# A change to a kernel

A Trainium2 kernel in raw Bass. Each change is traced through the code before it is run; then its result is given, and at the end why.

## The inputs

From the reference program:

~~~python
D_MODEL = 2048
BATCH = 1
SEQ = 256
DEPTH = 1
N_MIXERS = 3
CHUNK = 128
A_WIDTH = D_MODEL
A_HEADS = 8
A_HEAD_DIM = A_WIDTH // A_HEADS
B_WIDTH = D_MODEL
B_GROUPS = 4
B_GROUP_DIM = B_WIDTH // B_GROUPS
POOL_WINDOWS = (2, 4, 8, 16)
C_WIDTH = D_MODEL
CONV_WIDTH = 31
N_EXPERTS = 16
N_GROUPS = 4
EXPERTS_PER_GROUP = N_EXPERTS // N_GROUPS
TOP_K = 2
D_EXPERT = D_MODEL // 2
EXPERT_BLOCK = 128
RMS_EPS = 1e-6
LN_EPS = 1e-5
kernel_name = 'hybrid_gmlp_pool_conformer_grouped_moe'
_drawn_inputs = setup_inputs
def setup_inputs(seed: int = 0) -> dict:
    key = jax.random.key(seed)
    ks = iter(jax.random.split(key, 32))
    nrm = lambda shape, scale: jax.random.normal(next(ks), shape, jnp.float32) * scale
    na, nb, nc = (len(range(m, DEPTH, N_MIXERS)) for m in range(N_MIXERS))
    out_scale = (2.0 * DEPTH) ** -0.5
    return {
        'x': nrm((BATCH, SEQ, D_MODEL), 1.0),
        'norm_mix_g': 1.0 + nrm((DEPTH, D_MODEL), 0.05),
        'norm_ffn_g': 1.0 + nrm((DEPTH, D_MODEL), 0.05),
        'final_g': 1.0 + nrm((D_MODEL,), 0.05),
        'a_w_in': nrm((na, D_MODEL, 2 * A_WIDTH), D_MODEL ** -0.5),
        'a_v_gain': 1.0 + nrm((na, A_WIDTH), 0.05),
        'a_w_s': nrm((na, A_HEADS, CHUNK, CHUNK), 0.5 * CHUNK ** -0.5),
        'a_b_s': 1.0 + nrm((na, A_HEADS, CHUNK), 0.1),
        'a_w_out': nrm((na, A_WIDTH, D_MODEL), A_WIDTH ** -0.5 * out_scale),
        'b_w_in': nrm((nb, D_MODEL, B_WIDTH), D_MODEL ** -0.5),
        'b_w_grp': nrm((nb, B_GROUPS, B_GROUP_DIM, B_GROUP_DIM), B_GROUP_DIM ** -0.5),
        'b_b_grp': nrm((nb, B_GROUPS, B_GROUP_DIM), 0.02),
        'b_scale': 1.0 + nrm((nb, B_WIDTH), 0.1),
        'b_w_out': nrm((nb, B_WIDTH, D_MODEL), B_WIDTH ** -0.5 * out_scale),
        'c_w_in': nrm((nc, D_MODEL, 2 * C_WIDTH), D_MODEL ** -0.5),
        'c_dw_w': nrm((nc, CONV_WIDTH, C_WIDTH), CONV_WIDTH ** -0.5),
        'c_dw_b': nrm((nc, C_WIDTH), 0.02),
        'c_ln_g': 1.0 + nrm((nc, C_WIDTH), 0.05),
        'c_ln_b': nrm((nc, C_WIDTH), 0.02),
        'c_w_out': nrm((nc, C_WIDTH, D_MODEL), C_WIDTH ** -0.5 * out_scale),
        'router_w': nrm((D_MODEL, N_EXPERTS), D_MODEL ** -0.5),
        'router_b': nrm((N_EXPERTS,), 0.01),
        'moe_w_gate': nrm((DEPTH, N_EXPERTS, D_MODEL, D_EXPERT), D_MODEL ** -0.5),
        'moe_w_up': nrm((DEPTH, N_EXPERTS, D_MODEL, D_EXPERT), D_MODEL ** -0.5),
        'moe_w_down': nrm((DEPTH, N_EXPERTS, D_EXPERT, D_MODEL), D_EXPERT ** -0.5 * out_scale),
    }
def setup_inputs(seed=0):
    import zlib
    import numpy as np
    out = dict(_drawn_inputs(seed))
    spreads = {}
    factors = {}
    for name, (base, spread) in spreads.items():
        noise = np.random.default_rng([zlib.crc32(name.encode()), seed]).standard_normal(out[name].shape)
        drawn = base * np.exp(spread * noise) if base else spread * noise
        out[name] = __import__('jax').numpy.asarray(drawn.astype(out[name].dtype))
    for name, factor in factors.items():
        out[name] = (out[name] * factor).astype(out[name].dtype)
    return out
~~~

## The kernel

This version passes the check below. Parts that the changes do not touch are left out, as marked.

~~~python
import concourse.bass as bass
from concourse import mybir
from contextlib import ExitStack
def hybrid_trunk_kernel(nc, x_in, norm_mix_g, norm_ffn_g, final_g, a_w_in, a_v_gain, a_w_s, a_b_s,
                        a_w_out, router_w, router_b, w_gate, w_up, w_down, out):
    f32, f32r, bf16, i32 = mybir.dt.float32, mybir.dt.float32r, mybir.dt.bfloat16, mybir.dt.int32
    ALU = mybir.AluOpType
    ACT = mybir.ActivationFunctionType
    AX = mybir.AxisListType
    P = 128
    SEQ, D = x_in.shape[1], x_in.shape[2]
    NB = SEQ // P
    KD = D // P
    HEADS, CHUNK = a_w_s.shape[1], a_w_s.shape[2]
    HD = D // HEADS
    E, F = w_gate.shape[1], w_gate.shape[3]
    GROUPS = 4
    PER_GROUP = E // GROUPS
    TOK = 64
    BANK = 512
    PIECE = 1024
    SLOTS = 10
    ITEM_DOUBLES = 12
    PLAIN = 14
    HALF = 2048
    PIECE_UNITS = KD // 2
    PIECES_IN, PIECES_OUT = 2 * D // PIECE, D // PIECE
    PIECES = PIECES_IN + PIECES_OUT
    V_PARTS = (SEQ // P) * (D // BANK)
    GU = 8
    MORE = 8
    MAX_ITEMS = E + MORE
    RMS_EPS = 1e-6
    BIG = 1e30
    TINY = 1.2e-38
    QUAD = 32
    SET_OF = [0, 1, 0, 1, 1, 0]
    FAR = 1024.0
    with ExitStack() as ctx:
        def sb(name, shape, dt=f32, at=ctx):
            return at.enter_context(nc.sbuf_tensor(name, shape, dt))
        def sem(name):
            return ctx.enter_context(nc.semaphore(name))
        x = sb("x", [P, NB, D])
        ident = sb("ident", [P, P])
# ... lines 46 to 48 left out
        eps = sb("eps", [P, 2])
        ss = sb("ss", [P, 8])
        root = sb("root", [P, 8])
        rinv = sb("rinv", [P, 8])
        rw = sb("rw", [P, KD, E])
        quarter = rw[:, :, :].rearrange("p k e -> p (k e)")
        y = sb("y", [P, 2, BANK])
        x_row = y[:, 0, :]
        squares = y[:, :, :].rearrange("p a c -> p (a c)")
        xg_a = sb("xg_a", [P, KD // 2, TOK])
# ... lines 59 to 70 left out
        before = sb("before", [P, P], bf16, at=tables)
# ... lines 72 to 99 left out
        hid = sil
        hid_t = sil[:, :].rearrange("p (f t) -> p f t", f=4)
        place = sb("place", [P, NB, 2 * TOK])
        back = sb("back", [P, SEQ])
        xg_b = sb("xg_b", [P, KD // 2, TOK])
        def xg(k):
            return xg_a[:, k, :] if k < KD // 2 else xg_b[:, k - KD // 2, :]
# ... lines 107 to 117 left out
        def raw_unit(j):
            return blocks[:, j // 2, j % 2 * HALF:(j % 2 + 1) * HALF]
# ... lines 120 to 126 left out
        acc = sb("acc", [P, NB, D])
        late_b = sb("late_b", [P, 2 * HALF])
        early_acc = acc[:, :, :].rearrange("p n d -> p (n d)")
        def act_hi(k, n=1):
            half = act_first if k < KD // 2 else act_second
            return half[:, 0, k % (KD // 2):k % (KD // 2) + n, :]
        def act_lo(k, n=1):
            half = act_first if k < KD // 2 else act_second
            return half[:, 1, k % (KD // 2):k % (KD // 2) + n, :]
        bank = [ctx.enter_context(nc.psum_tensor(f"bank{b}", [P, BANK], f32)) for b in range(8)]
# ... lines 137 to 142 left out
        gain_loaded = sem("gain_loaded")
        unit_loaded = [sem(f"unit_loaded{j}") for j in range(PIECE_UNITS)]
        double_loaded = [sem(f"double_loaded{r}") for r in range(SLOTS + 1)]
# ... lines 146 to 161 left out
        sq_v_done = sem("sq_v_done")
        roots_done = sem("roots_done")
        norm_chain = sem("norm_chain")
        rinv_ready = sem("rinv_ready")
# ... lines 166 to 176 left out
        logits_done = sem("logits_done")
# ... lines 178 to 192 left out
        gathered = sem("gathered")
        xg_ready = sem("xg_ready")
        step_done = sem("step_done")
        sil_ready = sem("sil_ready")
        hid_ready = sem("hid_ready")
        hid_transposed = sem("hid_transposed")
        hid_t_ready = sem("hid_t_ready")
        y_ready = sem("y_ready")
        last_y_half_done = sem("last_y_half_done")
        last_y_ready = sem("last_y_ready")
        place_transposed = sem("place_transposed")
        back_ready = sem("back_ready")
        scattered = sem("scattered")
        acc_added = sem("acc_added")
        out_ready = sem("out_ready")
        stored = sem("stored")
        w_in_v = a_w_in[0].rearrange("(k p) c -> p k c", p=P)
        w_out_v = a_w_out[0].rearrange("(k p) c -> p k c", p=P)
        gate_v = w_gate[0].rearrange("e (j p s) c -> p e j (s c)", p=P, s=4)
        up_v = w_up[0].rearrange("e (j p s) c -> p e j (s c)", p=P, s=4)
        down_v = w_down[0].rearrange("e (j p s) c -> p e j (s c)", p=P, s=2)
        x_v = x_in[0].rearrange("(b p) d -> p b d", p=P)
        out_v = out[0].rearrange("(b p) d -> p b d", p=P)
        HOMES = [blocks[:, 4, :], blocks[:, 5, :], blocks[:, 7, :], blocks[:, 0, :], blocks[:, 1, :], late_a[:, :],
                 blocks[:, 2, :], blocks[:, 3, :], late_b[:, :], blocks[:, 6, :], early_acc]
        def slot(r):
            return HOMES[r]
        def slot_at(q):
            return q if q <= SLOTS else (q - 1) % SLOTS
        def load_at(q):
            return 1 if q <= SLOTS else (q - 1) // SLOTS + 1
        LOOP_SLOT = [slot_at(PLAIN * ITEM_DOUBLES + w) for w in (0, 1, 2, 3, 4, 5, 0, 1, 6, 7, 8, 9)]
        LOOP_FREE = [6 - 12, 7 - 12, 4 - 12, 5 - 12, 6 - 12, 7 - 12, 0, 1, 8 - 12, 9 - 12, 10 - 12, 11 - 12]
        LAST_SLOT = [LOOP_SLOT[w] for w in (2, 3, 4, 5, 6, 7, 8, 9, 10, 11, 2, 3)]
        LAST_FREE = [2 - 12, 3 - 12, 4 - 12, 5 - 12, 6 - 12, 7 - 12, 8 - 12, 9 - 12, 10 - 12, 11 - 12, 0, 1]
        BEFORE_LOOP = [len([q for q in range(PLAIN * ITEM_DOUBLES) if slot_at(q) == r]) for r in range(SLOTS)]
        def slot_of(i, unit, last=False):
            if isinstance(i, int):
                return slot_at(i * ITEM_DOUBLES + unit)
            return (LAST_SLOT if last else LOOP_SLOT)[unit]
        def load_of(i, unit, last=False):
            r = slot_of(i, unit, last)
            if isinstance(i, int):
                return double_loaded[r], 16 * load_at(i * ITEM_DOUBLES + unit)
            if not last and unit in (6, 7):
                return loaded_again[unit - 6], i * 16 + 16 * (1 - PLAIN)
            own = 2 if last and unit >= SLOTS else 1
            return double_loaded[r], i * 16 + 16 * (BEFORE_LOOP[r] - PLAIN + own)
        final_gain = slot(LAST_SLOT[2])[:, 0:D]
        block = ctx.enter_context(nc.Block())
        @block.sync
        def _(sp):
            sp.dma_start(vec_raw[0:KD, :], norm_mix_g[0].rearrange("(k p) -> k p", p=P)).then_inc(vecs_loaded, 16)
            sp.dma_start(vec_raw[KD:KD + HEADS, :], a_b_s[0]).then_inc(vecs_loaded, 16)
            def load_x(c):
                cols = slice(c * BANK, (c + 1) * BANK)
                sp.dma_start(x[:, :, cols], x_v[:, :, cols]).then_inc(x_loaded[c], 16)
            first = 2 * P
            sp.dma_start(x[:, :, 0:first], x_v[:, :, 0:first]).then_inc(first_x_loaded, 16)
# ... lines 252 to 280 left out
            def load_double(expert, unit, r, loaded):
                if unit < GU:
                    src = (gate_v, up_v)[unit % 2][:, expert, unit // 2, :]
                else:
                    src = down_v[:, expert, unit - GU, :]
                dst = slot(r)
                if not isinstance(expert, int):
                    dst = dst.unsqueeze(1)
                sp.dma_start(dst, src).then_inc(loaded, 16)
# ... lines 290 to 307 left out
            def expert_of(i):
                return bass.ds(sp.value_load(item_expert[0:1, bass.ds(i, 1)], min_val=0, max_val=E - 1), 1)
            with sp.Fori(PLAIN, last_item) as i:
                expert = expert_of(i)
                for unit in range(ITEM_DOUBLES):
                    sp.wait_ge(step_done, i * ITEM_DOUBLES + (LOOP_FREE[unit] + 1))
                    load_double(expert, unit, slot_of(i, unit), load_of(i, unit)[0])
            expert = expert_of(last_item)
            for unit in range(ITEM_DOUBLES):
                sp.wait_ge(step_done, last_item * ITEM_DOUBLES + (LAST_FREE[unit] + 1))
                load_double(expert, unit, slot_of(last_item, unit, last=True), double_loaded[LAST_SLOT[unit]])
            sp.wait_ge(step_done, last_item * ITEM_DOUBLES + 3)
            sp.dma_start(final_gain, final_g.rearrange("(a d) -> a d", a=1).to_broadcast([P, D]))\
              .then_inc(gain_loaded, 16)
            for n in range(2 * NB):
                b, c = n // 2, n % 2 * PIECE
                sp.wait_ge(out_ready, n + 1)
                sp.dma_start(out_v[:, b, c:c + PIECE], acc[:, b, c:c + PIECE]).then_inc(stored, 16)
            sp.wait_ge(stored, 16 * 2 * NB)
        @block.gpsimd
        def _(pool):
            nc.gpsimd.memset(ident[:, :], 0.0).then_inc(pool_step, 1)
            nc.gpsimd.memset(eps[:, :], RMS_EPS).then_inc(pool_step, 1)
            pool.wait_ge(pool_step, 2)
            nc.gpsimd.affine_select(out=ident[:, :], in_=ident[:, :], compare_op=ALU.not_equal, fill=1.0,
                                    base=0, pattern=[[-1, P]], channel_multiplier=1).then_inc(ident_ready, 1)
            pool.wait_ge(ws_loaded, 16)
            nc.gpsimd.affine_select(out=ws_raw, in_=ws_raw, compare_op=ALU.is_ge, fill=0.0, base=0,
                                    pattern=[[0, HEADS], [-1, CHUNK]], channel_multiplier=1).then_inc(ws_masked, 1)
            nc.gpsimd.memset(rwg[:, :, :], 0.0).then_inc(consts_ready, 1)
            nc.gpsimd.memset(ones[:, :], 1.0).then_inc(pool_step, 1)
            nc.gpsimd.memset(ones_row[:, :], 1.0).then_inc(pool_step, 1)
            nc.gpsimd.memset(before[:, :], 1.0).then_inc(pool_step, 1)
            nc.gpsimd.iota(tok_i[:, :], pattern=[[0, 2], [1, TOK]], base=0, channel_multiplier=0).then_inc(pool_step, 1)
            nc.gpsimd.iota(e_i[:, :], pattern=[[1, E]], base=0, channel_multiplier=0).then_inc(pool_step, 1)
            nc.gpsimd.iota(later_i[:, :, :], pattern=[[-1, PER_GROUP], [1, PER_GROUP]], base=0,
                           channel_multiplier=0).then_inc(pool_step, 1)
            nc.gpsimd.iota(q_i[:, :], pattern=[[1, MORE]], base=0, channel_multiplier=0).then_inc(pool_step, 1)
            pool.wait_ge(pool_step, 9)
            nc.gpsimd.affine_select(out=before[:, :], in_=before[:, :], compare_op=ALU.is_gt, fill=0.0, base=0,
                                    pattern=[[1, P]], channel_multiplier=-1).then_inc(pool_step, 1)
            pool.wait_ge(pool_step, 10)
            nc.gpsimd.affine_select(out=before[:, :], in_=before[:, :], compare_op=ALU.not_equal, fill=FAR, base=0,
                                    pattern=[[1, P]], channel_multiplier=-1).then_inc(consts_ready, 1)
            nc.gpsimd.tensor_copy(tok_of[:, :], tok_i[:, :]).then_inc(consts_ready, 1)
            nc.gpsimd.tensor_copy(e_idx[:, 0, :], e_i[:, :]).then_inc(consts_ready, 1)
            nc.gpsimd.tensor_scalar(wins_from[:, 0, :, :], later_i[:, :, :], 0.0, -TINY, ALU.is_lt, ALU.mult)\
              .then_inc(consts_ready, 1)
            nc.gpsimd.tensor_copy(q_idx[:, :, 0], q_i[:, :]).then_inc(consts_ready, 1)
            nc.gpsimd.memset(rank_of[:, :, :], -FAR).then_inc(consts_ready, 1)
            nc.gpsimd.memset(weight_of[:, :, :], 0.0).then_inc(consts_ready, 1)
        @block.scalar
        def _(act):
            act.wait_ge(vecs_transposed, 1)
            nc.scalar.copy(vec_cols[:, :], bank[0][:, 0:KD + HEADS]).then_inc(vecs_ready, 1)
            for g in range(KD // 2):
                act.wait_ge(x_scaled, g + 1)
                nc.scalar.copy(act_hi(2 * g, 2), xg_t[:, g % 2, :, :]).then_inc(act_hi_ready, 1)
            act.wait_ge(first_x_loaded, 16)
            for c in range(4):
                act.wait_ge(x_loaded[c], 16)
# ... lines 369 to 397 left out
            def high_halves(heads):
                for h in heads:
                    act.wait_ge(gated_t, h + 1)
                    nc.scalar.copy(act_hi(2 * h, 2).rearrange("p k n -> p (k n)"), bank[h % 4][:, :])\
                      .then_inc(act_hi_ready, 1)
# ... lines 403 to 405 left out
            def h2_by_features(half):
                for g in range(4 * half, 4 * half + 4):
                    act.wait_ge(h2_transposed, g + 1)
                    nc.scalar.copy(h2_t[:, 2 * g:2 * g + 2, :].rearrange("p k n -> p (k n)"), bank[4 + g % 4][:, :])\
                      .then_inc(h2_t_ready, 1)
# ... lines 411 to 423 left out
            for b in range(NB):
                nc.scalar.activation(expd[:, b, :], bank[1][:, b * E:(b + 1) * E], ACT.Exp, scale=rinv[:, 4 + b:5 + b],
                                     bias=red[:, b, 1:2], accum_out=red[:, b, 2:3]).then_inc(exp_done, 1)
            act.wait_ge(gathered, 1)
            nc.scalar.copy(x_row, bank[6][:, :]).then_inc(row_a_ready, 1)
            act.wait_ge(count_ready, 1)
            last_item = act.value_load(before_last[0:1, 0:1], min_val=E - 2, max_val=MAX_ITEMS - 2) + 1
            def item(i, first=False, last=False):
                act.wait_ge(place_transposed, i + 1)
                nc.scalar.copy(back[:, :], bank[5][:, 0:SEQ]).then_inc(back_ready, 1)
                if not last:
                    act.wait_ge(gathered, i * 2 + 3)
                    nc.scalar.copy(x_row, bank[6][:, :]).then_inc(row_a_ready, 1)
                act.wait_ge(step_done, i * ITEM_DOUBLES + GU)
                nc.scalar.activation(sil[TOK:P, :], bank[0][0:TOK, :], ACT.Silu).then_inc(sil_ready, 1)
                nc.scalar.activation(sil[0:TOK, :], bank[1][TOK:P, :], ACT.Silu).then_inc(sil_ready, 1)
                act.wait_ge(hid_transposed, i + 1)
                nc.scalar.copy(hid_t[:, :, :].rearrange("p f t -> p (f t)"), bank[4][:, :]).then_inc(hid_t_ready, 1)
                if first:
                    act.wait_ge(step_done, SLOTS + 1)
                    for b in range(NB):
                        nc.scalar.copy(acc[:, b, :], x[:, b, :]).then_inc(acc_set, 1)
                if last:
                    act.wait_ge(last_y_half_done, 1)
                    nc.scalar.copy(y[:, 0, :], bank[2][:, :]).then_inc(y_ready, 1)
                else:
                    act.wait_ge(step_done, (i + 1) * ITEM_DOUBLES)
                    nc.scalar.copy(y[:, 0, :], bank[2][:, :])
                    nc.scalar.copy(y[:, 1, :], bank[3][:, :]).then_inc(y_ready, 1)
            item(0, first=True)
            with act.Fori(1, last_item) as i:
                item(i)
            item(last_item, last=True)
            nc.scalar.activation(eps[:, 1:2], eps[:, 0:1], ACT.Sqrt)
            links = 0
            for b, ends in ((0, (D - BANK, D)), (1, (PIECE, D - BANK, D))):
                bias, at = eps[:, 0:1], 0
                for part, end in enumerate(ends):
                    total, shifted = ss[:, 2 * b + part:2 * b + part + 1], root[:, 2 * b + part:2 * b + part + 1]
                    act.wait_ge(acc_added, last_item * 8 + (4 * b + end // BANK))
                    nc.scalar.activation(x[:, b, at:end], acc[:, b, at:end], ACT.Square, accum_out=total)\
                      .then_inc(norm_chain, 1)
                    links += 1
                    act.wait_ge(norm_chain, links)
                    if end < D:
                        nc.scalar.activation(shifted, total, ACT.Identity, bias=bias, scale=1.0 / D)\
                          .then_inc(norm_chain, 1)
                        links += 1
                        bias, at = shifted, end
                nc.scalar.activation(root[:, 4 + b:5 + b], total, ACT.Sqrt, bias=bias, scale=1.0 / D)\
                  .then_inc(roots_done, 1)
        @block.vector
        def _(dve):
            V = nc.vector
            links = [0]
            def link(ins):
                links[0] += 1
                ins.then_inc(chain, 1)
                dve.wait_ge(chain, links[0])
            def split_tile(piece, k, tiles_before=None):
                n = piece * KD + k
# ... lines 485 to 496 left out
            def scale_x(g):
                dve.wait_ge(x_transposed, g + 1)
                if g >= 2:
                    dve.wait_ge(act_ready, g - 1)
                gain = vec_cols[:, 2 * g:2 * g + 2].unsqueeze(2).to_broadcast([P, 2, SEQ])
                V.tensor_tensor(xg_t[:, g % 2, :, :], bank[4 + g % 4][:, :].rearrange("p (k n) -> p k n", k=2), gain,
                                ALU.mult).then_inc(x_scaled, 1)
            def low_half_of_x(g):
                dve.wait_ge(act_hi_ready, g + 1)
                V.tensor_tensor(act_lo(2 * g, 2), xg_t[:, g % 2, :, :],
                                act_hi(2 * g, 2).bitcast(f32), ALU.subtract).then_inc(act_ready, 1)
# ... lines 508 to 521 left out
            def scale_v(part):
                b, cols = part % NB, slice(part // NB * BANK, (part // NB + 1) * BANK)
                V.scalar_tensor_tensor(out=v[:, b, cols], in0=v[:, b, cols], scalar=rinv[:, 2 + b:3 + b],
                                       in1=gain_bc[:, cols], op0=ALU.mult, op1=ALU.mult).then_inc(v_ready, 1)
            def gate_head(h):
                dve.wait_ge(mixed, h + 1)
                for b in range(NB):
                    cols = slice(h * HD, (h + 1) * HD)
                    last = V.scalar_tensor_tensor(out=u[:, b, cols], in0=bank[h % 4][:, b * HD:(b + 1) * HD],
                                                  scalar=vec_cols[:, KD + h:KD + h + 1],
                                                  in1=u[:, b, cols], op0=ALU.add, op1=ALU.mult)
                last.then_inc(gated, 1)
            def low_half(h):
                dve.wait_ge(act_hi_ready, KD // 2 + h + 1)
                V.tensor_tensor(act_lo(2 * h, 2).rearrange("p k n -> p (k n)"), bank[h % 4][:, :],
                                act_hi(2 * h, 2).rearrange("p k n -> p (k n)").bitcast(f32),
                                ALU.subtract).then_inc(act_ready, 1)
            def add_residual(piece, c, blocks=range(NB)):
                for b in blocks:
                    at = (piece - PIECES_IN) * PIECE + c * BANK
                    V.tensor_tensor(x[:, b, at:at + BANK], x[:, b, at:at + BANK],
                                    bank[4 * SET_OF[piece] + 2 * c + b][:, :], ALU.add).then_inc(h2_ready, 1)
# ... lines 544 to 640 left out
            def take_half(n, g):
                dve.wait_ge(row_transposed, 2 * n + (g + 1))
                dst = (xg_a, xg_b)[g][:, :, :].rearrange("p (h s) t -> p s h t", h=2)
                gain = ffn_gain[:, 8 * g:8 * g + 8].rearrange("p (h s) -> p s h", h=2)
                V.tensor_tensor(dst, bank[6 + g][:, :].rearrange("p (s h t) -> p s h t", s=4, h=2),
                                gain.unsqueeze(3).to_broadcast([P, 4, 2, TOK]), ALU.mult).then_inc(xg_ready, 1)
# ... lines 647 to 679 left out
            def add_back(scattered_before, parts=range(8)):
                for j in parts:
                    b, c = j // 4, j % 4
                    dve.wait_ge(scattered, scattered_before + (j + 1))
                    cols = slice(c * BANK, (c + 1) * BANK)
                    V.tensor_tensor(acc[:, b, cols], acc[:, b, cols], bank[5 + j % 3][:, :], ALU.add)\
                     .then_inc(acc_added, 1)
            dve.wait_ge(tables_ready, 1)
            last_item = dve.value_load(before_last[0:1, 0:1], min_val=E - 2, max_val=MAX_ITEMS - 2) + 1
            def take_second_row(n):
                dve.wait_ge(gathered, n * 2 + 2)
                dve.wait_ge(row_transposed, n * 2 + 1)
                V.tensor_copy(x_row, bank[7][:, :]).then_inc(row_b_ready, 1)
            def item(i, first=False, last=False):
                if not last:
                    for b in range(NB):
                        ins = V.tensor_scalar(pick[:, b, :], tok_of[:, 0:TOK], rank_of[:, b, bass.ds(i + 1, 1)],
                                              rinv[:, 4 + b:5 + b], ALU.is_equal, ALU.mult)
                    ins.then_inc(pick_ready, 1)
                for b in range(NB):
                    ins = V.tensor_scalar(place[:, b, :], tok_of[:, :], rank_of[:, b, bass.ds(i, 1)],
                                          weight_of[:, b, bass.ds(i, 1)], ALU.is_equal, ALU.mult)
                ins.then_inc(place_ready, 1)
                if not first:
                    dve.wait_ge(acc_set, NB)
                    add_back((i - 1) * 8)
                dve.wait_ge(sil_ready, i * 2 + 1)
                V.tensor_tensor(hid[TOK:P, :], sil[TOK:P, :], bank[0][TOK:P, :], ALU.mult)
                dve.wait_ge(sil_ready, i * 2 + 2)
                V.tensor_tensor(hid[0:TOK, :], sil[0:TOK, :], bank[1][0:TOK, :], ALU.mult).then_inc(hid_ready, 1)
                if last:
                    dve.wait_ge(step_done, (i + 1) * ITEM_DOUBLES)
                    V.tensor_copy(y[:, 1, :], bank[3][:, :]).then_inc(last_y_ready, 1)
                else:
                    take_second_row(i + 1)
                    take_half(i + 1, 0)
                    take_half(i + 1, 1)
# ... lines 717 to 719 left out
            with dve.Fori(1, last_item) as i:
                item(i)
            item(last_item, last=True)
            def finish(b, c):
                cols = slice(c * PIECE, (c + 1) * PIECE)
                V.scalar_tensor_tensor(out=acc[:, b, cols], in0=acc[:, b, cols], scalar=rinv[:, b:b + 1],
                                       in1=final_gain[:, cols], op0=ALU.mult, op1=ALU.mult).then_inc(out_ready, 1)
            def take_root(b):
                dve.wait_ge(roots_done, 4 + b)
                V.reciprocal(rinv[:, b:b + 1], root[:, 4 + b:5 + b]).then_inc(rinv_ready, 1)
                dve.wait_ge(rinv_ready, 4 + b)
            add_back(last_item * 8, range(6))
            take_root(0)
            dve.wait_ge(gain_loaded, 32)
            finish(0, 0)
            add_back(last_item * 8, range(6, 8))
            finish(0, 1)
            take_root(1)
            finish(1, 0)
            finish(1, 1)
        @block.tensor
        def _(pe):
            T = nc.tensor
            pe.wait_ge(ident_ready, 1)
            def keep_warm(bank_no, products):
                for _ in range(products):
                    T.matmul(bank[bank_no][:, 0:P], ident[:, :], ident[:, :], start=True, stop=True)
# ... lines 747 to 749 left out
            def transpose_pair(dst, src, g):
                for s in range(2):
                    for b in range(NB):
                        k = 2 * g + s
                        last = T.transpose(dst[:, s * SEQ + b * P:s * SEQ + (b + 1) * P],
                                           src[:, b, k * P:(k + 1) * P], ident[:, :])
                return last
            def every(step, cols, s):
                return cols.rearrange("p (n s) -> p s n", s=step)[:, s, :]
            def transpose_h2_pair(dst, g):
                for s in range(2):
                    for b in range(NB):
                        last = T.transpose(dst[:, s * SEQ + b * P:s * SEQ + (b + 1) * P],
                                           every(4, x[:, b, g // 2 * BANK:(g // 2 + 1) * BANK], g % 2 * 2 + s), ident[:, :])
                return last
# ... lines 765 to 776 left out
            def project_slab(bank_set, k):
                for c in range(2):
                    last = project_columns(bank_set, k, c)
                last.then_inc(tile_used, 1)
# ... lines 781 to 808 left out
            def mix_heads(heads):
                for h in heads:
                    for b in range(NB):
                        last = T.matmul(bank[h % 4][:, b * HD:(b + 1) * HD], ws_t[:, h, :],
                                        v[:, b, h * HD:(h + 1) * HD], start=True, stop=True)
                    last.then_inc(mixed, 1)
# ... lines 815 to 880 left out
            def gather(jj):
                for b in range(NB):
                    for h in range(2):
                        c = 2 * jj + h
                        last = T.matmul(bank[6 + jj][h * TOK:(h + 1) * TOK, :], pick[:, b, :],
                                        x[:, b, c * BANK:(c + 1) * BANK], start=(b == 0), stop=(b == NB - 1))
                last.then_inc(gathered, 1)
            def transpose_rows(n, jj):
                pe.wait_ge((row_a_ready, row_b_ready)[jj], n + 1)
                for s in range(4):
                    last = T.transpose(bank[6 + jj][:, s * P:(s + 1) * P], every(4, x_row, s), ident[:, :])
                last.then_inc(row_transposed, 1)
            def scatter(added_before, parts, last=False):
                for j in parts:
                    b, jj, h = j // 4, j % 4 // 2, j % 2
                    if last and j == 2:
                        pe.wait_ge(last_y_ready, 1)
                    if j >= 3:
                        pe.wait_ge(acc_added, added_before + (j - 2))
                    T.matmul(bank[5 + j % 3][:, :], back[h * TOK:(h + 1) * TOK, b * P:(b + 1) * P],
                             y[h * TOK:(h + 1) * TOK, jj, :], start=True, stop=True).then_inc(scattered, 1)
            keep_warm(4, 4)
            pe.wait_ge(pick_ready, 1)
# ... lines 904 to 909 left out
            def item(i, first=False, last=False):
                def gate_or_up(unit):
                    r = slot_of(i, unit, last)
                    pe.wait_ge(*load_of(i, unit, last))
                    for s in range(4):
                        for c in range(2):
                            at = TOK * ((unit + c) % 2)
                            ins = T.matmul(bank[c][at:at + TOK, :], xg(unit // 2 * 4 + s),
                                            slot(r)[:, s * F + c * BANK:s * F + (c + 1) * BANK],
                                            start=(unit < 2 and s == 0), stop=(unit >= GU - 2 and s == 3))
                    ins.then_inc(step_done, 1)
# ... lines 921 to 936 left out
                if first:
                    pe.wait_ge(xg_ready, 2)
                gate_or_up(4)
                gate_or_up(5)
                if not first:
                    pe.wait_ge(acc_added, i * 8)
                pe.wait_ge(place_ready, i + 1)
                for b in range(NB):
                    ins = T.transpose(bank[5][:, b * P:(b + 1) * P], place[:, b, :], ident[:, :])
                ins.then_inc(place_transposed, 1)
                if not last:
                    pe.wait_ge(pick_ready, i + 2)
# ... lines 949 to 951 left out
                if not last:
                    gather(1)
                    transpose_rows(i + 1, 0)
                pe.wait_ge(hid_ready, i + 1)
                for f in range(4):
                    ins = T.transpose(bank[4][:, f * P:(f + 1) * P],
                                      every(2, hid[:, f // 2 * SEQ:(f // 2 + 1) * SEQ], f % 2), ident[:, :])
                ins.then_inc(hid_transposed, 1)
                if not last:
                    transpose_rows(i + 1, 1)
                pe.wait_ge(hid_t_ready, i + 1)
                for unit in range(GU, ITEM_DOUBLES):
                    r, j = slot_of(i, unit, last), unit - GU
                    pe.wait_ge(*load_of(i, unit, last))
                    split = last and j == 3
                    for first_col in ((0, 2) if split else (0,)):
                        for s in range(2):
                            hidden = hid_t[:, j % 2 * 2 + s, TOK:P] if j < 2 else hid_t[:, j % 2 * 2 + s, 0:TOK]
                            for c in range(first_col, first_col + 2 if split else 4):
                                at = TOK * (c % 2)
                                ins = T.matmul(bank[2 + c // 2][at:at + TOK, :], hidden,
                                               slot(r)[:, s * D + c * BANK:s * D + (c + 1) * BANK],
                                               start=(j == 0 and s == 0), stop=(j == 3 and s == 1))
                        if split and first_col == 0:
                            ins.then_inc(last_y_half_done, 1)
                    ins.then_inc(step_done, 1)
            item(0, first=True)
            for i in range(1, PLAIN):
                item(i)
            with pe.Fori(PLAIN, last_item) as i:
                item(i)
            item(last_item, last=True)
            pe.wait_ge(y_ready, last_item + 1)
            pe.wait_ge(back_ready, last_item + 1)
            scatter(last_item * 8, range(8), last=True)
_INS = ['x', 'norm_mix_g', 'norm_ffn_g', 'final_g', 'a_w_in', 'a_v_gain', 'a_w_s', 'a_b_s', 'a_w_out',
        'router_w', 'router_b', 'moe_w_gate', 'moe_w_up', 'moe_w_down']
def kernel(**inputs):
    import numpy as np
    import concourse.bacc as bacc
    from concourse.bass_utils import run_bass_kernel_spmd
    nc = bacc.Bacc("TRN2", target_bir_lowering=False, num_devices=1)
    arrays, args = {}, []
    for name in _INS:
        a = np.ascontiguousarray(inputs[name])
        arrays[f"in_{name}"] = a
        args.append(nc.dram_tensor(f"in_{name}", a.shape, mybir.dt.from_np(a.dtype), kind="ExternalInput").ap())
    shape = inputs['x'].shape
    args.append(nc.dram_tensor("out", shape, mybir.dt.float32, kind="ExternalOutput").ap())
    hybrid_trunk_kernel(nc, *args)
    r = run_bass_kernel_spmd(nc, [arrays], core_ids=[0])
    return r.results[0]["out"]
~~~

## The check

Each version is built for the chip and then run in the instruction-level simulator with its race detector on. The run must end, and the outputs must be finite and agree with the reference within bounds. A version can fail by a data race, a semaphore race, a deadlock, NaN or inf, wrong values, a read of memory that it has not written, or a refusal by the build. The simulator fills memory that was never written with NaN and refuses most reads of bytes that still belong to an earlier tile.

## Change 1, to the kernel above

~~~diff
--- before.py
+++ after.py
@@ -52,6 +52,7 @@
         rinv = sb("rinv", [P, 8])
         rw = sb("rw", [P, KD, E])
         quarter = rw[:, :, :].rearrange("p k e -> p (k e)")
+        unit_row = quarter[0:1, 0:P]
         y = sb("y", [P, 2, BANK])
         x_row = y[:, 0, :]
         squares = y[:, :, :].rearrange("p a c -> p (a c)")
@@ -198,19 +199,24 @@
         hid_transposed = sem("hid_transposed")
         hid_t_ready = sem("hid_t_ready")
         y_ready = sem("y_ready")
-        last_y_half_done = sem("last_y_half_done")
         last_y_ready = sem("last_y_ready")
         place_transposed = sem("place_transposed")
         back_ready = sem("back_ready")
         scattered = sem("scattered")
         acc_added = sem("acc_added")
-        out_ready = sem("out_ready")
+        dve_out_ready = sem("dve_out_ready")
+        act_out_ready = sem("act_out_ready")
+        unit_row_ready = sem("unit_row_ready")
+        gain_spread = sem("gain_spread")
+        gain_ready = sem("gain_ready")
+        last_half_loaded = sem("last_half_loaded")
         stored = sem("stored")
         w_in_v = a_w_in[0].rearrange("(k p) c -> p k c", p=P)
         w_out_v = a_w_out[0].rearrange("(k p) c -> p k c", p=P)
         gate_v = w_gate[0].rearrange("e (j p s) c -> p e j (s c)", p=P, s=4)
         up_v = w_up[0].rearrange("e (j p s) c -> p e j (s c)", p=P, s=4)
         down_v = w_down[0].rearrange("e (j p s) c -> p e j (s c)", p=P, s=2)
+        last_down_v = w_down[0].rearrange("e (r p s) c -> e r p s c", p=P, s=4)
         x_v = x_in[0].rearrange("(b p) d -> p b d", p=P)
         out_v = out[0].rearrange("(b p) d -> p b d", p=P)
         HOMES = [blocks[:, 4, :], blocks[:, 5, :], blocks[:, 7, :], blocks[:, 0, :], blocks[:, 1, :], late_a[:, :],
@@ -238,7 +244,10 @@
                 return loaded_again[unit - 6], i * 16 + 16 * (1 - PLAIN)
             own = 2 if last and unit >= SLOTS else 1
             return double_loaded[r], i * 16 + 16 * (BEFORE_LOOP[r] - PLAIN + own)
+        gain_row = x[0:1, 0, :]
         final_gain = slot(LAST_SLOT[2])[:, 0:D]
+        scaled = slot(LAST_SLOT[4])[:, 0:D].rearrange("p (b c) -> p b c", b=NB)
+        junk = slot(LAST_SLOT[5])
         block = ctx.enter_context(nc.Block())
         @block.sync
         def _(sp):
@@ -313,16 +322,28 @@
                     sp.wait_ge(step_done, i * ITEM_DOUBLES + (LOOP_FREE[unit] + 1))
                     load_double(expert, unit, slot_of(i, unit), load_of(i, unit)[0])
             expert = expert_of(last_item)
-            for unit in range(ITEM_DOUBLES):
+            for unit in range(GU):
+                if unit == 6:
+                    sp.wait_ge(gathered, last_item * 2 + 2)
+                    sp.dma_start(gain_row, final_g.rearrange("(a d) -> a d", a=1)).then_inc(gain_loaded, 16)
                 sp.wait_ge(step_done, last_item * ITEM_DOUBLES + (LAST_FREE[unit] + 1))
                 load_double(expert, unit, slot_of(last_item, unit, last=True), double_loaded[LAST_SLOT[unit]])
-            sp.wait_ge(step_done, last_item * ITEM_DOUBLES + 3)
-            sp.dma_start(final_gain, final_g.rearrange("(a d) -> a d", a=1).to_broadcast([P, D]))\
-              .then_inc(gain_loaded, 16)
-            for n in range(2 * NB):
-                b, c = n // 2, n % 2 * PIECE
-                sp.wait_ge(out_ready, n + 1)
-                sp.dma_start(out_v[:, b, c:c + PIECE], acc[:, b, c:c + PIECE]).then_inc(stored, 16)
+            for unit in range(GU, ITEM_DOUBLES):
+                n, r = unit - GU, LAST_SLOT[unit]
+                dst = slot(r).rearrange("p (s c) -> p s c", s=4)
+                src = last_down_v[expert, n % 2, :, :, n // 2 * PIECE:(n // 2 + 1) * PIECE]\
+                    .rearrange("e p s c -> (e p) s c")
+                sp.wait_ge(step_done, last_item * ITEM_DOUBLES + (LAST_FREE[unit] + 1))
+                if unit < ITEM_DOUBLES - 1:
+                    sp.dma_start(dst, src).then_inc(double_loaded[r], 16)
+                else:
+                    sp.dma_start(dst[:, 0:2, :], src[:, 0:2, :]).then_inc(double_loaded[r], 16)
+                    sp.dma_start(dst[:, 2:4, :], src[:, 2:4, :]).then_inc(last_half_loaded, 16)
+            for b in range(NB):
+                sp.wait_ge(dve_out_ready, 2 * b + 2)
+                sp.dma_start(out_v[:, b, PIECE:D], acc[:, b, PIECE:D]).then_inc(stored, 16)
+                sp.wait_ge(act_out_ready, b + 1)
+                sp.dma_start(out_v[:, b, 0:PIECE], acc[:, b, 0:PIECE]).then_inc(stored, 16)
             sp.wait_ge(stored, 16 * 2 * NB)
         @block.gpsimd
         def _(pool):
@@ -356,6 +377,8 @@
             nc.gpsimd.tensor_copy(q_idx[:, :, 0], q_i[:, :]).then_inc(consts_ready, 1)
             nc.gpsimd.memset(rank_of[:, :, :], -FAR).then_inc(consts_ready, 1)
             nc.gpsimd.memset(weight_of[:, :, :], 0.0).then_inc(consts_ready, 1)
+            pool.wait_ge(logits_done, 1)
+            nc.gpsimd.memset(unit_row, 1.0).then_inc(unit_row_ready, 1)
         @block.scalar
         def _(act):
             act.wait_ge(vecs_transposed, 1)
@@ -429,6 +452,11 @@
             act.wait_ge(count_ready, 1)
             last_item = act.value_load(before_last[0:1, 0:1], min_val=E - 2, max_val=MAX_ITEMS - 2) + 1
             def item(i, first=False, last=False):
+                if last:
+                    act.wait_ge(gain_spread, 1)
+                    for c in range(4):
+                        ins = nc.scalar.copy(final_gain[:, c * BANK:(c + 1) * BANK], bank[4 + c][:, :])
+                    ins.then_inc(gain_ready, 1)
                 act.wait_ge(place_transposed, i + 1)
                 nc.scalar.copy(back[:, :], bank[5][:, 0:SEQ]).then_inc(back_ready, 1)
                 if not last:
@@ -444,7 +472,8 @@
                     for b in range(NB):
                         nc.scalar.copy(acc[:, b, :], x[:, b, :]).then_inc(acc_set, 1)
                 if last:
-                    act.wait_ge(last_y_half_done, 1)
+                    nc.scalar.activation(eps[:, 1:2], eps[:, 0:1], ACT.Sqrt)
+                    act.wait_ge(step_done, i * ITEM_DOUBLES + GU + 2)
                     nc.scalar.copy(y[:, 0, :], bank[2][:, :]).then_inc(y_ready, 1)
                 else:
                     act.wait_ge(step_done, (i + 1) * ITEM_DOUBLES)
@@ -454,24 +483,40 @@
             with act.Fori(1, last_item) as i:
                 item(i)
             item(last_item, last=True)
-            nc.scalar.activation(eps[:, 1:2], eps[:, 0:1], ACT.Sqrt)
             links = 0
-            for b, ends in ((0, (D - BANK, D)), (1, (PIECE, D - BANK, D))):
-                bias, at = eps[:, 0:1], 0
-                for part, end in enumerate(ends):
-                    total, shifted = ss[:, 2 * b + part:2 * b + part + 1], root[:, 2 * b + part:2 * b + part + 1]
-                    act.wait_ge(acc_added, last_item * 8 + (4 * b + end // BANK))
-                    nc.scalar.activation(x[:, b, at:end], acc[:, b, at:end], ACT.Square, accum_out=total)\
-                      .then_inc(norm_chain, 1)
-                    links += 1
-                    act.wait_ge(norm_chain, links)
-                    if end < D:
-                        nc.scalar.activation(shifted, total, ACT.Identity, bias=bias, scale=1.0 / D)\
-                          .then_inc(norm_chain, 1)
-                        links += 1
-                        bias, at = shifted, end
-                nc.scalar.activation(root[:, 4 + b:5 + b], total, ACT.Sqrt, bias=bias, scale=1.0 / D)\
+            def link(ins):
+                nonlocal links
+                links += 1
+                ins.then_inc(norm_chain, 1)
+                act.wait_ge(norm_chain, links)
+            for b in range(NB):
+                act.wait_ge(acc_added, last_item * 8 + (2 * b + 2))
+                link(nc.scalar.activation(junk[:, b * PIECE:(b + 1) * PIECE], acc[:, b, 0:PIECE], ACT.Square,
+                                          accum_out=ss[:, b:b + 1]))
+            link(nc.scalar.activation(root[:, 1:2], ss[:, 1:2], ACT.Identity, bias=eps[:, 0:1], scale=1.0 / D))
+            act.wait_ge(step_done, (last_item + 1) * ITEM_DOUBLES)
+            nc.scalar.copy(y[:, 1, :], bank[3][:, :]).then_inc(last_y_ready, 1)
+            def square(n, b, c):
+                act.wait_ge(scattered, last_item * 8 + (5 + n))
+                link(nc.scalar.activation(junk[:, (4 + n) * BANK:(5 + n) * BANK], bank[6 * b + c][:, :], ACT.Square,
+                                          accum_out=ss[:, 2 + n:3 + n]))
+            def add_to_mean(n, at, bias):
+                link(nc.scalar.activation(root[:, at:at + 1], ss[:, n:n + 1], ACT.Identity, bias=bias, scale=1.0 / D))
+            def take_root(b, n, bias):
+                nc.scalar.activation(root[:, 4 + b:5 + b], ss[:, n:n + 1], ACT.Sqrt, bias=bias, scale=1.0 / D)\
                   .then_inc(roots_done, 1)
+            square(0, 0, 0)
+            add_to_mean(2, 2, eps[:, 0:1])
+            act.wait_ge(sq_v_done, NB + 1)
+            take_root(0, 6, root[:, 2:3])
+            square(2, 1, 0)
+            add_to_mean(4, 3, root[:, 1:2])
+            square(3, 1, 1)
+            take_root(1, 5, root[:, 3:4])
+            for b in range(NB):
+                act.wait_ge(rinv_ready, 4 + b)
+                nc.scalar.activation(acc[:, b, 0:PIECE], scaled[:, b, :], ACT.Copy, scale=rinv[:, b:b + 1])\
+                  .then_inc(act_out_ready, 1)
         @block.vector
         def _(dve):
             V = nc.vector
@@ -708,8 +753,15 @@
                 dve.wait_ge(sil_ready, i * 2 + 2)
                 V.tensor_tensor(hid[0:TOK, :], sil[0:TOK, :], bank[1][0:TOK, :], ALU.mult).then_inc(hid_ready, 1)
                 if last:
-                    dve.wait_ge(step_done, (i + 1) * ITEM_DOUBLES)
-                    V.tensor_copy(y[:, 1, :], bank[3][:, :]).then_inc(last_y_ready, 1)
+                    for n, j in enumerate((0, 1, 4, 5)):
+                        dve.wait_ge(scattered, i * 8 + (n + 1))
+                        cols = slice(j % 4 * BANK, (j % 4 + 1) * BANK)
+                        V.tensor_tensor(acc[:, j // 4, cols], acc[:, j // 4, cols], bank[5 - n % 2][:, :], ALU.add)\
+                         .then_inc(acc_added, 1)
+                    dve.wait_ge(gain_ready, 1)
+                    dve.wait_ge(acc_added, i * 8 + 4)
+                    for b in range(NB):
+                        V.tensor_tensor(scaled[:, b, :], acc[:, b, 0:PIECE], final_gain[:, 0:PIECE], ALU.mult)
                 else:
                     take_second_row(i + 1)
                     take_half(i + 1, 0)
@@ -720,23 +772,22 @@
             with dve.Fori(1, last_item) as i:
                 item(i)
             item(last_item, last=True)
-            def finish(b, c):
-                cols = slice(c * PIECE, (c + 1) * PIECE)
-                V.scalar_tensor_tensor(out=acc[:, b, cols], in0=acc[:, b, cols], scalar=rinv[:, b:b + 1],
-                                       in1=final_gain[:, cols], op0=ALU.mult, op1=ALU.mult).then_inc(out_ready, 1)
-            def take_root(b):
+            dve.wait_ge(norm_chain, NB)
+            dve.wait_ge(scattered, last_item * 8 + 6)
+            copied = junk[:, 6 * BANK:7 * BANK]
+            link(V.tensor_copy(copied, bank[1][:, :]))
+            V.tensor_tensor_reduce(out=junk[:, 7 * BANK:8 * BANK], in0=bank[1][:, :], in1=copied, scale=1.0,
+                                   scalar=ss[:, 0:1], op0=ALU.mult, op1=ALU.add, accum_out=ss[:, 6:7])\
+             .then_inc(sq_v_done, 1)
+            for b in range(NB):
                 dve.wait_ge(roots_done, 4 + b)
                 V.reciprocal(rinv[:, b:b + 1], root[:, 4 + b:5 + b]).then_inc(rinv_ready, 1)
                 dve.wait_ge(rinv_ready, 4 + b)
-            add_back(last_item * 8, range(6))
-            take_root(0)
-            dve.wait_ge(gain_loaded, 32)
-            finish(0, 0)
-            add_back(last_item * 8, range(6, 8))
-            finish(0, 1)
-            take_root(1)
-            finish(1, 0)
-            finish(1, 1)
+                for c in range(2):
+                    cols = slice((2 + c) * BANK, (3 + c) * BANK)
+                    V.scalar_tensor_tensor(out=acc[:, b, cols], in0=bank[6 * b + c][:, :], scalar=rinv[:, b:b + 1],
+                                           in1=final_gain[:, cols], op0=ALU.mult, op1=ALU.mult)\
+                     .then_inc(dve_out_ready, 1)
         @block.tensor
         def _(pe):
             T = nc.tensor
@@ -890,11 +941,9 @@
                 for s in range(4):
                     last = T.transpose(bank[6 + jj][:, s * P:(s + 1) * P], every(4, x_row, s), ident[:, :])
                 last.then_inc(row_transposed, 1)
-            def scatter(added_before, parts, last=False):
+            def scatter(added_before, parts):
                 for j in parts:
                     b, jj, h = j // 4, j % 4 // 2, j % 2
-                    if last and j == 2:
-                        pe.wait_ge(last_y_ready, 1)
                     if j >= 3:
                         pe.wait_ge(acc_added, added_before + (j - 2))
                     T.matmul(bank[5 + j % 3][:, :], back[h * TOK:(h + 1) * TOK, b * P:(b + 1) * P],
@@ -937,9 +986,19 @@
                 if first:
                     pe.wait_ge(xg_ready, 2)
                 gate_or_up(4)
+                if last:
+                    pe.wait_ge(acc_added, i * 8)
+                    pe.wait_ge(gain_loaded, 32)
+                    pe.wait_ge(unit_row_ready, 1)
+                    for c in range(4):
+                        ins = T.matmul(bank[4 + c][:, :], unit_row, gain_row[:, c * BANK:(c + 1) * BANK],
+                                       start=True, stop=True)
+                    ins.then_inc(gain_spread, 1)
                 gate_or_up(5)
                 if not first:
                     pe.wait_ge(acc_added, i * 8)
+                if last:
+                    pe.wait_ge(gain_ready, 1)
                 pe.wait_ge(place_ready, i + 1)
                 for b in range(NB):
                     ins = T.transpose(bank[5][:, b * P:(b + 1) * P], place[:, b, :], ident[:, :])
@@ -952,38 +1011,70 @@
                 if not last:
                     gather(1)
                     transpose_rows(i + 1, 0)
+                def preload(b):
+                    for c in range(2):
+                        T.matmul(bank[6 * b + c][:, :], ident[:, :], acc[:, b, (2 + c) * BANK:(3 + c) * BANK],
+                                 start=True, stop=False)
+                if last:
+                    preload(1)
                 pe.wait_ge(hid_ready, i + 1)
                 for f in range(4):
-                    ins = T.transpose(bank[4][:, f * P:(f + 1) * P],
-                                      every(2, hid[:, f // 2 * SEQ:(f // 2 + 1) * SEQ], f % 2), ident[:, :])
+                    cols = every(4, hid[:, :], f) if last else every(2, hid[:, f // 2 * SEQ:(f // 2 + 1) * SEQ], f % 2)
+                    ins = T.transpose(bank[4][:, f * P:(f + 1) * P], cols, ident[:, :])
                 ins.then_inc(hid_transposed, 1)
-                if not last:
+                if last:
+                    preload(0)
+                else:
                     transpose_rows(i + 1, 1)
                 pe.wait_ge(hid_t_ready, i + 1)
+                if last:
+                    return
                 for unit in range(GU, ITEM_DOUBLES):
-                    r, j = slot_of(i, unit, last), unit - GU
-                    pe.wait_ge(*load_of(i, unit, last))
-                    split = last and j == 3
-                    for first_col in ((0, 2) if split else (0,)):
-                        for s in range(2):
-                            hidden = hid_t[:, j % 2 * 2 + s, TOK:P] if j < 2 else hid_t[:, j % 2 * 2 + s, 0:TOK]
-                            for c in range(first_col, first_col + 2 if split else 4):
-                                at = TOK * (c % 2)
-                                ins = T.matmul(bank[2 + c // 2][at:at + TOK, :], hidden,
-                                               slot(r)[:, s * D + c * BANK:s * D + (c + 1) * BANK],
-                                               start=(j == 0 and s == 0), stop=(j == 3 and s == 1))
-                        if split and first_col == 0:
-                            ins.then_inc(last_y_half_done, 1)
+                    r, j = slot_of(i, unit), unit - GU
+                    pe.wait_ge(*load_of(i, unit))
+                    for s in range(2):
+                        hidden = hid_t[:, j % 2 * 2 + s, TOK:P] if j < 2 else hid_t[:, j % 2 * 2 + s, 0:TOK]
+                        for c in range(4):
+                            at = TOK * (c % 2)
+                            ins = T.matmul(bank[2 + c // 2][at:at + TOK, :], hidden,
+                                           slot(r)[:, s * D + c * BANK:s * D + (c + 1) * BANK],
+                                           start=(j == 0 and s == 0), stop=(j == 3 and s == 1))
                     ins.then_inc(step_done, 1)
+            def last_down(i, unit):
+                n, r = unit - GU, slot_of(i, unit, last=True)
+                pe.wait_ge(*load_of(i, unit, last=True))
+                for s in range(4):
+                    if unit == ITEM_DOUBLES - 1 and s == 2:
+                        pe.wait_ge(last_half_loaded, 16)
+                    hidden = hid_t[:, s, 0:TOK] if n % 2 else hid_t[:, s, TOK:P]
+                    for c in range(2):
+                        ins = T.matmul(bank[2 + n // 2][c * TOK:(c + 1) * TOK, :], hidden,
+                                       slot(r)[:, s * PIECE + c * BANK:s * PIECE + (c + 1) * BANK],
+                                       start=(n % 2 == 0 and s == 0), stop=(n % 2 == 1 and s == 3))
+                ins.then_inc(step_done, 1)
             item(0, first=True)
             for i in range(1, PLAIN):
                 item(i)
             with pe.Fori(PLAIN, last_item) as i:
                 item(i)
             item(last_item, last=True)
+            last_down(last_item, GU)
+            last_down(last_item, GU + 1)
             pe.wait_ge(y_ready, last_item + 1)
             pe.wait_ge(back_ready, last_item + 1)
-            scatter(last_item * 8, range(8), last=True)
+            for n, j in enumerate((0, 1, 4, 5)):
+                b, h = j // 4, j % 2
+                if n >= 2:
+                    pe.wait_ge(acc_added, last_item * 8 + (n - 1))
+                T.matmul(bank[5 - n % 2][:, :], back[h * TOK:(h + 1) * TOK, b * P:(b + 1) * P],
+                         y[h * TOK:(h + 1) * TOK, 0, :], start=True, stop=True).then_inc(scattered, 1)
+            last_down(last_item, GU + 2)
+            last_down(last_item, GU + 3)
+            pe.wait_ge(last_y_ready, 1)
+            for b in range(NB):
+                for h in range(2):
+                    T.matmul(bank[6 * b + h][:, :], back[h * TOK:(h + 1) * TOK, b * P:(b + 1) * P],
+                             y[h * TOK:(h + 1) * TOK, 1, :], start=False, stop=True).then_inc(scattered, 1)
 _INS = ['x', 'norm_mix_g', 'norm_ffn_g', 'final_g', 'a_w_in', 'a_v_gain', 'a_w_s', 'a_b_s', 'a_w_out',
         'router_w', 'router_b', 'moe_w_gate', 'moe_w_up', 'moe_w_down']
 def kernel(**inputs):
~~~

### Trace

1. Hunks in order.
   - `unit_row` is a view of `rw`, partition 0, columns 0:128.
   - `last_y_half_done` and `out_ready` go. `dve_out_ready`, `act_out_ready`, `unit_row_ready`, `gain_spread`, `gain_ready` and `last_half_loaded` arrive, with `last_down_v`.
   - `gain_row` is in `x`. `final_gain`, `scaled` and `junk` are slots.
   - SP: gain row load before unit 6, down units in a new layout, a split unit 11, four new stores.
   - Pool: a memset of `unit_row`.
   - ACT: gain copies from banks 4-7, early Sqrt, new norm chain, copy of bank 3, final scaling.
   - DVE: four adds from banks 5/4, `scaled`, a reduce over bank 1, four final products.
   - PE: gain broadcast, `preload`, new hid transposes, `last_down`, new scatters into banks 5/4 and 0, 1, 6, 7.

2. Slots. `slot_at(168+w)` is (167+w)%10, so LOOP_SLOT = [7,8,9,0,1,2,7,8,3,4,5,6] and LAST_SLOT = [9,0,1,2,7,8,3,4,5,6,9,0]. `final_gain` is slot 1 (unit 2), `scaled` slot 7 (unit 4), `junk` slot 8 (unit 5). No later unit reuses 1, 7 or 8. Each is 4096 wide, so `junk` up to 8*BANK = 4096 just fits.

3. Is slot 1 free when ACT writes it? `gain_spread` follows `gate_or_up(4)` on PE, and the Trainium skill's tensor engine page has matmuls complete in program order; unit 2 is finished. `scaled` and `junk` are written only after last-item scatters, hence after units 4 and 5.

4. `gain_row` overwrites x row 0. SP waits `gathered >= last_item*2+2`. One gather precedes item 0, item 0 adds three and each later non-last item adds two, so the value is met by `gather(1)` of item last-1, the last reader of x on PE. The ACT copy of x into acc is ordered by `acc_set`, then `acc_added`, then PE's wait on it. Could SP starve PE here? Unit 6 already waits for step last*12-3, later than that gather in PE's order, and units 0-5 are issued first. No cycle.

5. `unit_row`: Pool waits `logits_done >= 1`, then memsets; PE waits `unit_row_ready`. Other uses of `quarter` or `rw` are in left-out lines; nothing printed touches them later. Both matmul operands are f32 with K=1 at partition 0, which is legal.

6. Gain broadcast in banks 4-7. PE first waits `acc_added >= i*8`, so banks 5-7 of the previous scatter are read. Bank 4 was read by ACT before `hid_t_ready` = i, waited in item i-1. Is every previous scatter issued before unit 4? In the passing code the same wait stood after unit 5 with only gates 4 and 5 between, so yes. `gain_loaded` 32 is the second load, as formerly. ACT's first last-item act is the wait on `gain_spread`; its item last-1 y and back copies are already done, so PE's scatter is not held. PE waits `gain_ready` before bank 5 is transposed into.

7. Preloads. `preload(1)` writes banks 6, 7 after `gain_ready`; `preload(0)` writes banks 0, 1 after `hid_ready`, which follows both silus and both products. They read acc columns 1024:2048, complete at `acc_added` i*8. The later adds touch columns 0:1024 only. After start=True the bits are set over the whole bank; no printed matmul enters banks 0, 1, 6, 7 before the start=False ones, and `last_down` uses 2 and 3. Adding works.

8. Layout of down. Gate c=0 lands in bank0[0:64], so hid[TOK:P] holds features 0..511 and hid[0:TOK] 512..1023. `every(4, hid, f)` gives column 4p+f. `last_down_v` row is r*512+4p+s. n%2==0 takes r=0 with `TOK:P`; n%2==1 takes r=1 with `0:TOK`. Both match. Columns n//2 go to bank 2 or 3, c at rows c*64, matching `y[h*TOK.., jj]`. Starts are at n even, s=0, per 64-row half; these are different quadrants, so neither clears the other.

9. Loads. The source is `[1,128,4,1024]` merged by "(e p)", destination `[128,4,1024]`; the e dimension has size 1. Whether the builder merges it is a small open risk. Unit 8 and 9 slots 5, 6; unit 10 slot 9 waits step +1; unit 11 slot 0 waits step +2. Unit 11's first half gives 16 on `double_loaded[0]`, the second has its own semaphore and PE waits it at s==2.

10. Y and scatters. ACT waits step last*12+10, after `last_down` GU+1; y_ready becomes last+1. Scatters n=0..3 use banks 5, 4, 5, 4; n=2 waits `acc_added` +1, n=3 +2. Bank 5 was freed by `back_ready`, bank 4 by `hid_t_ready`. DVE adds j=0,1,4,5 from `5 - n%2`, the same banks, then waits +4 and `gain_ready` before `scaled`. ACT's squares wait +2 and +4: block 0 and block 1, right.

11. Final scatters raise scattered to +5 (bank 0), +6 (bank 1), +7 (bank 6), +8 (bank 7). `square(0)` waits 5, `square(2)` 7, `square(3)` 8; DVE waits 6 before bank 1. Concurrent readers stay on different banks: ACT 0 with DVE 1, then ACT 6/7 with DVE 0/1. DVE's block 1 pass follows `roots_done` 5, after both ACT squares.

12. Does `junk` collide? DVE writes 6*BANK..8*BANK, while ACT's squares n=2,3 write the same ranges. ACT waits `sq_v_done >= NB+1` before them, and that comes from DVE's reduce, which also reads `copied`. The earlier count is in left-out lines; if it is NB, as the constant implies, 3 is met only by the reduce.

13. Sums. ss6 = ss0 + bank 1 squares; root2 = ss2/D+eps; take_root(0) gives (ss0+ss2+ss6's part)/D+eps. Block 1: root1 from ss1, root3 adds ss4, the root adds ss5. Both complete, eps once. DVE reads ss0 after `norm_chain` 2, which only the two squares give. The `tensor_tensor_reduce` has one PSUM tensor (bank 1) and one SBUF tensor: legal on VectorE. Its pointer `scalar` as start value depends on the builder.

14. Same-engine reads: `copied` goes through `link`, ss and root through ACT's `link`. `links` is local to the ACT function, so `nonlocal` is valid. The adds are waited at +4 before `scaled`. No printed loop body changes DVE's `chain`.

15. Output. ACT overwrites acc[:, b, 0:PIECE] after `rinv_ready` 4+b; DVE's `scaled` reads are older in a strict FIFO that then waited `chain`. SP waits `dve_out_ready` 2 and 4, `act_out_ready` 1 and 2; four stores give 64.

16. Removed waits: `last_y_half_done` is replaced by the step wait, and DVE's `last_y_ready` by ACT's. The end has no cycle: PE needs `last_y_ready`, ACT needs only step (last+1)*12 for it, and PE reaches that after DVE's first two adds.

17. Weighing. No printed line yields a fault. The riskiest access is the shared `junk` range, closed by `act.wait_ge(sq_v_done, NB + 1)` subject to the hidden count. Residual doubts are that count, other uses of `quarter`, and builder acceptance of the reduce and of "(e p)". The forecast is a pass.

Verdict before the run: it passes the check (chance of passing: 77 in 100).

### Result

The version passed the check. It also gave the right result on a Trainium2 chip.

## Why change 1 passed

A near version failed with a data race:

~~~text
PsumBankConflict: PSUM bank conflict (core 0): Activation READ(bank3) and the earlier DVE READ(bank3) both use PSUM bank 3, partitions 0-31, and nothing orders them: the earlier instruction is DVE instruction #573 and engine Activation is only synchronized with DVE instructions through #570.
Prior Instruction I-1785 : DVE TensorCopy wait:S[step_done]>=R[DVE_tmp_1782] out=[dt.float32@y_set+768:[[1024, 128], [1, 256]]] in=[dt.float32@bank3_set+256:[[512, 128], [1, 256]]]  update:S[last_y_ready]++1
[cut]
~~~

From that version to this one:

~~~diff
--- before.py
+++ after.py
@@ -496,5 +496,5 @@
             link(nc.scalar.activation(root[:, 1:2], ss[:, 1:2], ACT.Identity, bias=eps[:, 0:1], scale=1.0 / D))
             act.wait_ge(step_done, (last_item + 1) * ITEM_DOUBLES)
-            nc.scalar.copy(y[:, 1, 0:SEQ], bank[3][:, 0:SEQ]).then_inc(last_y_ready, 1)
+            nc.scalar.copy(y[:, 1, :], bank[3][:, :]).then_inc(last_y_ready, 1)
             def square(n, b, c):
                 act.wait_ge(scattered, last_item * 8 + (5 + n))
@@ -763,6 +763,4 @@
                     for b in range(NB):
                         V.tensor_tensor(scaled[:, b, :], acc[:, b, 0:PIECE], final_gain[:, 0:PIECE], ALU.mult)
-                    dve.wait_ge(step_done, (i + 1) * ITEM_DOUBLES)
-                    V.tensor_copy(y[:, 1, SEQ:BANK], bank[3][:, SEQ:BANK]).then_inc(last_y_ready, 1)
                 else:
                     take_second_row(i + 1)
@@ -1073,5 +1071,5 @@
             last_down(last_item, GU + 2)
             last_down(last_item, GU + 3)
-            pe.wait_ge(last_y_ready, 2)
+            pe.wait_ge(last_y_ready, 1)
             for b in range(NB):
                 for h in range(2):
~~~

The easiest place to break was bank 3 after the final down projection. Both engines could be released by the same `step_done` value, `(last_item + 1) * ITEM_DOUBLES`.

In the near version ACT read `bank[3][:, 0:SEQ]` and DVE read `bank[3][:, SEQ:BANK]`. The columns were disjoint and both were reads, but nothing ordered them. The message names the DVE TensorCopy, whose input starts at `bank3_set+256`, and an Activation READ of bank 3. The Activation side is likely the `y[:, 1, 0:SEQ]` copy. Activation was synchronized with DVE only through #570, and the conflict was with #573.

The deciding rule is stated by the message and by the Trainium skill's PSUM page. Two engines may not use one bank in the same 32-partition quadrant at once, reads against reads included.

Here `nc.scalar.copy(y[:, 1, :], bank[3][:, :])` reads the whole bank on one engine. The DVE copy is gone, and PE waits for `last_y_ready` 1 instead of 2.

The later tail pairs different banks as well: ACT squares bank 0 while DVE reads bank 1. DVE reads bank 0 only after `roots_done` 4 and banks 6 and 7 only after `roots_done` 5, each behind ACT's squares of those banks.

The trace in hindsight. The forecast was right. Step 11 applied the deciding rule to banks 0, 1, 6 and 7 but left out bank 3. Step 16 only noted that ACT took over `last_y_ready`, and step 17 ranked the `junk` range as riskiest, so the nearest risk was not closed by name. Step 16 is false in "ACT needs only step (last+1)*12 for it": ACT first passes `acc_added` last_item*8+2 and +4. PE issues the four scatters behind those before `last_down(last_item, GU + 2)`, so there is still no cycle. Steps 5 and 12 rested partly on left-out lines, and step 9 on the builder. The pass settles that the "(e p)" merge and the reduce are accepted. The hidden `sq_v_done` count remains unprinted.

To carry over. When the evacuation of a PSUM bank is moved or split between ScalarE and VectorE, check every pair of accesses by bank and quadrant, reads included. Disjoint columns do not separate two engines.
